# A change to a kernel

A Trainium2 kernel in Tile. Each change is traced through the code before it is run; then its result is given, and at the end why.

## The inputs

From the reference program:

~~~python
D_MODEL = 1024
BATCH = 1
SEQ = 1024
DEPTH = 1
CONV_W = D_MODEL
CONV_K = 3
M_HEADS = 8
M_V = D_MODEL
M_DV = M_V // M_HEADS
M_DK = M_DV // 2
M_QK = M_HEADS * M_DK
QK_CONV_K = 4
CHUNK = 64
P_HEADS = 8
N_KEYS = 128
N_EXPERTS = N_KEYS * N_KEYS
P_TOPK = 16
P_DQ = 256
P_DKH = P_DQ // 2
P_BLOCK = 128
EPS = 1e-6
_IN_SIZES = (CONV_W, CONV_W, CONV_W, M_QK, M_QK, M_V, M_V, M_HEADS, M_HEADS, D_MODEL, D_MODEL)
IN_WIDTH = sum(_IN_SIZES)
SPLIT_IDX = tuple(int(s) for s in np.cumsum(_IN_SIZES)[:-1])
kernel_name = "hybrid_conv_mlstm_peer_block"
_drawn_inputs = setup_inputs
def setup_inputs(seed: int = 0) -> dict:
    key = jax.random.key(seed)
    ks = jax.random.split(key, 24)
    L, D = DEPTH, D_MODEL
    def nrm(k, shape, scale):
        return jax.random.normal(k, shape, jnp.float32) * scale
    return {
        "x": nrm(ks[0], (BATCH, SEQ, D), 1.0),
        "c": nrm(ks[1], (BATCH, D), 1.0),
        "w_ada": nrm(ks[2], (L, D, 6 * D), 0.2 * D ** -0.5),
        "b_ada": nrm(ks[3], (L, 6 * D), 0.02),
        "norm1_pre": 1.0 + nrm(ks[4], (L, D), 0.05),
        "norm1_post": 1.0 + nrm(ks[5], (L, D), 0.05),
        "w_in": nrm(ks[6], (L, D, IN_WIDTH), D ** -0.5),
        "conv_a_w": nrm(ks[7], (L, CONV_K, CONV_W), CONV_K ** -0.5),
        "conv_qk_w": nrm(ks[8], (L, QK_CONV_K, 2 * M_QK), QK_CONV_K ** -0.5),
        "b_igate": nrm(ks[9], (L, M_HEADS), 0.1),
        "b_fgate": jnp.linspace(3.0, 6.0, M_HEADS, dtype=jnp.float32)[None, :] + nrm(ks[10], (L, M_HEADS), 0.1),
        "mh_norm_w": 1.0 + nrm(ks[11], (L, M_V), 0.05),
        "w_branch_a": nrm(ks[12], (L, CONV_W, D), CONV_W ** -0.5),
        "w_branch_m": nrm(ks[13], (L, M_V, D), M_V ** -0.5),
        "w_out": nrm(ks[14], (L, D, D), D ** -0.5),
        "norm2_pre": 1.0 + nrm(ks[15], (L, D), 0.05),
        "norm2_post": 1.0 + nrm(ks[16], (L, D), 0.05),
        "peer_wq": nrm(ks[17], (L, D, P_HEADS * P_DQ), D ** -0.5),
        "peer_subkeys": nrm(ks[18], (L, P_HEADS, 2, N_KEYS, P_DKH), P_DKH ** -0.5),
        "peer_u": nrm(ks[19], (L, N_EXPERTS, D), D ** -0.5),
        "peer_v": nrm(ks[20], (L, N_EXPERTS, D), D ** -0.5),
    }
def setup_inputs(seed=0):
    import zlib
    import numpy as np
    out = dict(_drawn_inputs(seed))
    spreads = {}
    factors = {'norm1_pre': 3.208,
     'norm1_post': 4.194,
     'b_igate': 200.0,
     'mh_norm_w': 7.074,
     'norm2_post': 8.0}
    for name, (base, spread) in spreads.items():
        noise = np.random.default_rng([zlib.crc32(name.encode()), seed]).standard_normal(out[name].shape)
        drawn = base * np.exp(spread * noise) if base else spread * noise
        out[name] = __import__('jax').numpy.asarray(drawn.astype(out[name].dtype))
    for name, factor in factors.items():
        out[name] = (out[name] * factor).astype(out[name].dtype)
    return out
~~~

## The kernel

This version passes the check below.

~~~python
from contextlib import ExitStack
import concourse.bass as bass
import concourse.tile as tile
from concourse import mybir
from concourse._compat import with_exitstack
F32 = mybir.dt.float32
F32R = mybir.dt.float32r
BF = mybir.dt.bfloat16
F16 = mybir.dt.float16
I32 = mybir.dt.int32
U32 = mybir.dt.uint32
U16 = mybir.dt.uint16
AF = mybir.ActivationFunctionType
OP = mybir.AluOpType
AX = mybir.AxisListType
PSUM = bass.MemoryType.PSUM
DRAM = bass.MemoryType.DRAM
T = 1024
D = 1024
ND = D // 128
TH = 512
NB = TH // 128
H = 8
DV = 128
NK = 128
TOPK = 16
EPS = 1e-6
NEG = -3.0e38
NG = 4
TD = T - 128 * NG
NBD = TD // 128
HD = 4
UGB = 5
LAG = 3
MAN = True
GSC = 4096.0
GRP = 4
RATE1 = 2.5
RATE2 = 2.6
CNT = [TOPK // (a + 1) for a in range(TOPK)]
OFF = [sum(CNT[:a]) for a in range(TOPK + 1)]
NCAND = OFF[TOPK]
DBG = {}
@with_exitstack
def block_kernel(ctx, tc, xT, cT, w_ada, b_ada, n1pre, n1post, w_in, w_if, conv_a, conv_qk, b_ig, b_fg,
                 mhw, w_a, w_m, w_out, n2pre, n2post, wq, skT, u_tab, v_tab, uT, out):
    nc = tc.nc
    V, S, G, PE = nc.vector, nc.scalar, nc.gpsimd, nc.tensor
    const = ctx.enter_context(tc.tile_pool(name="const", bufs=1))
    gp = ctx.enter_context(tc.tile_pool(name="gp", bufs=3))
    hp_ = ctx.enter_context(tc.tile_pool(name="hp", bufs=2))
    wp = ctx.enter_context(tc.tile_pool(name="wp", bufs=2))
    ps = ctx.enter_context(tc.tile_pool(name="ps", bufs=1, space=PSUM))
    dr = ctx.enter_context(tc.tile_pool(name="dr", bufs=1, space=DRAM))
    front = ExitStack()
    sp = front.enter_context(tc.tile_pool(name="sp", bufs=1))
    bigp = front.enter_context(tc.tile_pool(name="bigp", bufs=4))
    def dbg(name, ap):
        if name in DBG:
            nc.sync.dma_start(DBG[name], ap)
    def big(shape, dt, name):
        return bigp.tile(shape, dt, name=name, tag="big")
    def pj(shape=None, dt=F32):
        return ps.tile(shape or [128, TH], dt, name="pj", tag="pj", bufs=4)
    def pa(shape, dt=F32):
        return ps.tile(shape, dt, name="pa", tag="acc", bufs=2)
    def pm(shape, dt=F32):
        return ps.tile(shape, dt, name="pm", tag="pm", bufs=2)
    def col(src, n, name):
        t = const.tile([128, n], F32, name=name)
        nc.scalar.dma_start(t, src)
        return t
    ones = const.tile([128, 128], F32, name="ones")
    V.memset(ones, 1.0)
    diff = const.tile([128, 128], I32, name="diff")
    G.iota(diff, pattern=[[1, 128]], base=0, channel_multiplier=-1)
    ident = const.tile([128, 128], F32, name="ident")
    V.tensor_scalar(ident, diff, 0.0, None, op0=OP.is_equal)
    cmaskT = const.tile([128, 128], F32, name="cmaskT")
    V.tensor_scalar(cmaskT, diff, 0.0, 1.0e30, op0=OP.is_lt, op1=OP.mult)
    selh = const.tile([8, H, 64], F32, name="selh")
    V.tensor_copy(selh, ident[0:8, 0:8, None].to_broadcast([8, H, 64]))
    msk32 = const.tile([128, 32, 32], BF, name="msk32")
    G.iota(msk32, pattern=[[1, 32], [-1, 32]], base=0, channel_multiplier=0,
           allow_small_or_imprecise_dtypes=True)
    V.tensor_scalar(msk32, msk32, 0.0, None, op0=OP.is_equal)
    iota16 = const.tile([128, TOPK], BF, name="iota16")
    G.iota(iota16, pattern=[[1, TOPK]], base=0, channel_multiplier=0, allow_small_or_imprecise_dtypes=True)
    offs = const.tile([128, TOPK], BF, name="offs")
    dcnt = const.tile([128, TOPK], F32, name="dcnt")
    iota4 = const.tile([128, 128, 4], F16, name="iota4")
    G.iota(iota4, pattern=[[1, 128], [0, 4]], base=0, channel_multiplier=0, allow_small_or_imprecise_dtypes=True)
    qd = const.tile([128, 4, 32], I32, name="qd")
    G.iota(qd, pattern=[[0, 4], [1, 32]], base=128, channel_multiplier=-1)
    V.tensor_scalar(qd, qd, 31, None, op0=OP.bitwise_and)
    quad = const.tile([128, 128], F32, name="quad")
    V.tensor_scalar(quad, qd.rearrange("p a b -> p (a b)"), 0.0, None, op0=OP.is_equal)
    for a in range(TOPK):
        V.memset(offs[:, a:a + 1], float(OFF[a]))
        V.memset(dcnt[:, a:a + 1], float(128 * CNT[a - 1] if a else 0))
    c_sb = col(cT, ND, "c_sb")
    bada = col(b_ada, 48, "bada")
    n1pre_c = col(n1pre, ND, "n1pre_c")
    n1post_c = col(n1post, ND, "n1post_c")
    n2pre_c = col(n2pre, ND, "n2pre_c")
    n2post_c = col(n2post, ND, "n2post_c")
    mhw_c = col(mhw, ND, "mhw_c")
    ca_c = const.tile([128, ND, 3], F32, name="ca_c")
    nc.scalar.dma_start(ca_c, conv_a)
    cqk_c = const.tile([128, ND, 4], F32, name="cqk_c")
    nc.scalar.dma_start(cqk_c, conv_qk)
    big_c = const.tile([8, 1], F32, name="big_c")
    nc.scalar.dma_start(big_c, b_ig)
    bfg_c = const.tile([8, 1], F32, name="bfg_c")
    nc.scalar.dma_start(bfg_c, b_fg)
    mhw2 = const.tile([128, ND], F32, name="mhw2")
    V.tensor_scalar(mhw2, mhw_c, 0.5, None, op0=OP.mult)
    th = const.tile([128, ND], F32, name="cth")
    S.activation(th, c_sb, AF.Tanh, scale=0.5)
    csil = const.tile([128, ND], F32, name="csil")
    V.scalar_tensor_tensor(csil, th, 1.0, c_sb, op0=OP.add, op1=OP.mult)
    csm = const.tile([128, ND, 32], F32, name="csm")
    V.memset(csm, 0.0)
    V.tensor_scalar(csm[:, :, 0], csil, 0.5, None, op0=OP.mult)
    ada = const.tile([128, 48], F32, name="ada")
    def adaln(j0, j1):
        for j in range(j0, j1):
            w = big([128, ND, 512], F32, "wada")
            nc.sync.dma_start(w, w_ada[j])
            p = pj()
            for dc in range(ND):
                q = dc % 4
                PE.matmul(p[32 * q:32 * q + 32, :], csm[:, dc, :], w[:, dc, :], start=(dc < 4), stop=(dc >= 4),
                          tile_position=(0, 32 * q))
            r = sp.tile([128, 512], F32, name="adar", tag="t512", bufs=4)
            V.tensor_copy(r, p)
            p2 = pm([128, 4])
            for k in range(4):
                PE.matmul(p2[:, k:k + 1], r[:, 128 * k:128 * k + 128], ones[:, 0:1], start=True, stop=True)
            V.tensor_add(ada[:, 4 * j:4 * j + 4], p2, bada[:, 4 * j:4 * j + 4])
    sh1, g1, sh2, g2 = ada[:, 0:8], ada[:, 16:24], ada[:, 24:32], ada[:, 40:48]
    A1 = const.tile([128, ND], F32, name="A1")
    A2 = const.tile([128, ND], F32, name="A2")
    gw1 = const.tile([128, ND], F32, name="gw1")
    gw2 = const.tile([128, ND], F32, name="gw2")
    gw2q = const.tile([128, 256], F32, name="gw2q")
    adaln(0, 4)
    V.scalar_tensor_tensor(A1, ada[:, 8:16], 1.0, n1pre_c, op0=OP.add, op1=OP.mult)
    def diag(j, pool):
        dg = pool.tile([128, 128], F32, name="dg", tag="dg", bufs=1)
        V.tensor_scalar(dg, ident, gw2[:, j:j + 1], None, op0=OP.mult)
        return dg
    def ada_rest():
        adaln(4, 12)
        V.scalar_tensor_tensor(A2, ada[:, 32:40], 1.0, n2pre_c, op0=OP.add, op1=OP.mult)
        V.tensor_mul(gw1, g1, n1post_c)
        V.tensor_mul(gw2, g2, n2post_c)
        p = pm([128, 256])
        for j in range(ND):
            q = j // 2
            PE.matmul(p[32 * q:32 * q + 32, 128 * (j % 2):128 * (j % 2) + 128], ones[:, 0:32], diag(j, sp),
                      start=True, stop=True, tile_position=(0, 32 * q))
        V.tensor_copy(gw2q, p)
    bg, later, count = [], [], [0]
    def pump(n):
        if bg:
            bg[1] += n
            while bg and bg[1] >= 1:
                bg[1] -= 1
                if next(bg[0], None) is None:
                    bg.clear()
        count[0] += 1.0 / ND
        while later and later[0][0] <= count[0]:
            later.pop(0)[1]()
    def halves(src, fill=None):
        out_ = []
        for i in range(ND // HD):
            raw = wp.tile([128, HD, 128], F32, name="wr", tag="wr", bufs=5)
            if fill is None:
                nc.sync.dma_start(raw, src[:, HD * i:HD * i + HD, :])
            else:
                fill(raw, slice(HD * i, HD * i + HD))
            hi = wp.tile([128, HD, 128], F32R, name="wh", tag="wh", bufs=3)
            S.copy(hi, raw)
            lo = wp.tile([128, HD, 128], F32R, name="wl", tag="wl", bufs=3)
            V.tensor_sub(lo, raw, hi.bitcast(F32))
            out_.append((hi, lo))
        return out_
    def proj_w(w, x, n=TH):
        xh, xl = x
        p = pj([128, n])
        for dc in range(ND):
            wh, wl = (z[:, dc % HD, :] for z in w[dc // HD])
            PE.matmul(p, wh, xh[:, dc, :], start=(dc == 0), stop=False)
            PE.matmul(p, wh, xl[:, dc, :], start=False, stop=False)
            PE.matmul(p, wl, xh[:, dc, :], start=False, stop=(dc == ND - 1))
            pump(rate[0] / ND)
        return p
    def proj(src, x):
        return proj_w(halves(src), x)
    def rsqrt(o, s, scale, shape, tag, pool=sp):
        n = shape[0]
        m = pool.tile(shape, F32, name="rs_m", tag=tag, bufs=4 if tag == "t512" else 2)
        V.tensor_scalar(m, s, scale, EPS, op0=OP.mult, op1=OP.add)
        r = o
        S.activation(r, m, AF.Sqrt)
        V.reciprocal(r, r)
        t = pool.tile(shape, F32, name="rs_t", tag=tag, bufs=4 if tag == "t512" else 2)
        V.tensor_mul(t, r, r)
        V.tensor_mul(t, t, m)
        V.tensor_scalar(t, t, -0.5, 1.5, op0=OP.mult, op1=OP.add)
        V.tensor_mul(o, r, t)
    def rms_bcast(x):
        sq = big([128, ND, TH], F32, "sq")
        S.activation(sq, x, AF.Square)
        p = pj()
        for dc in range(ND):
            q = dc % 4
            PE.matmul(p[32 * q:32 * q + 32, :], ones[:, 0:32], sq[:, dc, :], start=(dc < 4), stop=(dc >= 4),
                      tile_position=(0, 32 * q))
        r = sp.tile([128, TH], F32, name="rstd", tag="rstd", bufs=1)
        S.copy(r, p)
        p = pj()
        PE.matmul(p, ones, r, start=True, stop=True)
        rsqrt(r, p, 1.0 / (32 * D), [128, TH], "t512")
        return r
    def norm_mod(x, A, sh, keep):
        r = rms_bcast(x)
        hi = hp_.tile([128, ND, TH], F32R, name="hhi", tag="h")
        lo = hp_.tile([128, ND, TH], F32R, name="hlo", tag="h")
        hf = big([128, ND, TH], F32, "hf") if keep else None
        for dc in range(ND):
            t = sp.tile([128, TH], F32, name="nm", tag="t512", bufs=4)
            V.scalar_tensor_tensor(t, x[:, dc, :], A[:, dc:dc + 1], r, op0=OP.mult, op1=OP.mult)
            f = hf[:, dc, :] if keep else t
            V.tensor_scalar(f, t, sh[:, dc:dc + 1], None, op0=OP.add)
            S.copy(hi[:, dc, :], f)
            V.tensor_sub(lo[:, dc, :], f, hi[:, dc, :].bitcast(F32))
        return (hi, lo), hf
    halo = const.tile([128, ND, 2], F32, name="halo")
    V.memset(halo, 0.0)
    halo_qk = const.tile([128, ND, 3], F32, name="halo_qk")
    V.memset(halo_qk, 0.0)
    m_car = const.tile([8, 1], F32, name="m_car")
    V.memset(m_car, 0.0)
    Cst = const.tile([128, H, DV + 1], F32, name="Cst")
    V.memset(Cst, 0.0)
    T_A, T_M, T_O, T_Q = w_a, w_m, w_out, wq
    x2n_d = dr.tile([T, D], F32, name="x2n_d")
    h2n_d = dr.tile([T, D], F32, name="h2n_d")
    def win(kind, j):
        base = {"c": 0, "b": 8, "x": 16, "q": 24, "k": 28, "v": 32, "o": 40, "ga": 48, "gm": 56}[kind]
        return w_in[base + j]
    def mixer(hf):
        x = big([128, ND, TH], F32, "xt")
        nc.sync.dma_start(x, xT[hf])
        h, _ = norm_mod(x, A1, sh1, False)
        qr = big([128, 8, TH], F32, "qr")
        qs = qr[:, 0:4, :]
        ipre, f, t2, b = (qr[0:8, 4 + k, :] for k in range(4))
        M = sp.tile([8, TH], F32, name="M", tag="t512", bufs=4)
        def fill(raw, sl):
            V.memset(raw, 0.0)
            nc.sync.dma_start(raw[:, :, 0:8], w_if[:, sl, 0:8])
            nc.sync.dma_start(raw[:, :, 32:40], w_if[:, sl, 8:16])
        pi = proj_w(halves(None, fill), h)
        V.tensor_scalar(ipre, pi[0:8], big_c, None, op0=OP.add)
        V.tensor_scalar(f, pi[32:40], bfg_c, None, op0=OP.add)
        S.activation(t2, f, AF.Abs)
        S.activation(t2, t2, AF.Exp, scale=-1.0)
        S.activation(t2, t2, AF.Ln, bias=1.0)
        V.scalar_tensor_tensor(f, f, 0.0, t2, op0=OP.min, op1=OP.subtract)
        chm = sp.tile([8, TH], F32, name="chm", tag="t512", bufs=4)
        V.memset(chm, 1.0)
        V.memset(chm[:, 0:TH:128], 0.0)
        V.tensor_tensor_scan(b, chm, f, 0.0, op0=OP.mult, op1=OP.add)
        a, tmp, d0 = ipre, f, t2
        V.tensor_sub(a, ipre, b)
        V.memset(d0, 0.0)
        V.tensor_copy(d0[:, 128:TH:128], b[:, 127:TH - 1:128])
        V.tensor_tensor_scan(M, d0, a, m_car, op0=OP.add, op1=OP.max)
        mp = sp.tile([8, NB], F32, name="mp")
        V.tensor_copy(mp[:, 0:1], m_car)
        V.tensor_add(mp[:, 1:NB], b[:, 127:TH - 1:128], M[:, 127:TH - 1:128])
        V.tensor_add(m_car, b[:, TH - 1:TH], M[:, TH - 1:TH])
        dec = sp.tile([8, NB], F32, name="dec")
        V.tensor_sub(dec, mp, M[:, 127:TH:128])
        S.activation(dec, dec, AF.Exp)
        r3 = lambda z: z.rearrange("p (c t) -> p c t", c=NB)
        pack = sp.tile([128, TH], F32, name="pack", tag="t512", bufs=4)
        V.memset(pack, 0.0)
        V.tensor_copy(pack[0:8], a)
        V.tensor_sub(r3(tmp), r3(a), M[:, 127:TH:128][:, :, None].to_broadcast([8, NB, 128]))
        S.activation(pack[32:40], tmp, AF.Exp)
        V.tensor_add(tmp, b, M)
        S.activation(pack[64:72], tmp, AF.Exp, scale=-1.0)
        ein = t2
        V.tensor_sub(r3(ein), mp[:, :, None].to_broadcast([8, NB, 128]), r3(M))
        S.activation(ein, ein, AF.Exp)
        Mr = b
        V.tensor_copy(Mr, M)
        pt = pj([128, NB, 128])
        for c in range(NB):
            PE.transpose(pt[:, c, :], pack[:, 128 * c:128 * c + 128], ident)
        pc = sp.tile([128, NB, 72], F32, name="pc", tag="pc", bufs=1)
        V.tensor_copy(pc, pt[:, :, 0:72])
        pd = pm([128, 4, NB])
        for hp in range(4):
            for s in range(2):
                PE.matmul(pd[64 * s:64 * s + 64, hp, :], selh[:, 2 * hp + s, :], dec, start=True, stop=True)
        decc = sp.tile([128, 4, NB], F32, name="decc", tag="decc", bufs=1)
        V.tensor_copy(decc, pd)
        qk = big([128, ND, TH], F32, "qk")
        for j in range(ND):
            p = proj(win("q", j) if j < 4 else win("k", j - 4), h)
            e = sp.tile([128, TH + 3], F32, name="cin", tag="t512", bufs=4)
            V.tensor_copy(e[:, 0:3], halo_qk[:, j, :])
            S.copy(e[:, 3:], p)
            V.tensor_copy(halo_qk[:, j, :], e[:, TH:])
            t = sp.tile([128, TH], F32, name="cacc", tag="t512", bufs=4)
            V.tensor_scalar(t, e[:, 0:TH], cqk_c[:, j, 0:1], None, op0=OP.mult)
            for k in range(1, 4):
                V.scalar_tensor_tensor(t, e[:, k:k + TH], cqk_c[:, j, k:k + 1], t, op0=OP.mult, op1=OP.add)
            S.activation(qk[:, j, :], t, AF.Tanh, scale=0.5)
            V.scalar_tensor_tensor(qk[:, j, :], qk[:, j, :], 1.0, t, op0=OP.add, op1=OP.mult)
            V.tensor_scalar(qk[:, j, :], qk[:, j, :], 0.5, None, op0=OP.mult)
            if j < 4:
                pe = pm([128, TH])
                for s in range(2):
                    PE.matmul(pe[64 * s:64 * s + 64], selh[:, 2 * j + s, :], ein, start=True, stop=True)
                V.scalar_tensor_tensor(qs[:, j, :], qk[:, j, :], 0.125, pe, op0=OP.mult, op1=OP.mult)
        v1 = big([128, NB, H, DV + 1], F32, "v1")
        V.memset(v1[:, :, :, DV:DV + 1], 1.0)
        for hd in range(H):
            p = proj(win("v", hd), h)
            t = sp.tile([128, TH], F32, name="vt", tag="t512", bufs=4)
            S.copy(t, p)
            p2 = pm([128, NB, 128])
            for c in range(NB):
                PE.transpose(p2[:, c, :], t[:, 128 * c:128 * c + 128], ident)
            V.tensor_copy(v1[:, :, hd, 0:DV], p2)
        nums = v1
        for c in range(NB):
            tsl = slice(128 * c, 128 * c + 128)
            W = sp.tile([128, H, 128], F32, name="W", tag="W", bufs=2)
            for g4 in range(2):
                p = pm([128, 4, 128])
                for k in range(4):
                    for s in range(2):
                        PE.matmul(p[64 * s:64 * s + 64, k, :], selh[:, 2 * k + g4, :], Mr[:, tsl],
                                  start=True, stop=True)
                for k in range(4):
                    hd = 2 * k + g4
                    V.scalar_tensor_tensor(W[:, 4 * g4 + k, :], p[:, k, :], pc[:, c, hd:hd + 1], cmaskT,
                                           op0=OP.subtract, op1=OP.max)
            S.activation(W, W, AF.Exp, scale=-1.0)
            for g4 in range(2):
                p = pm([128, 4, 128])
                for k in range(4):
                    o = 64 * g4
                    PE.matmul(p[:, k, :], qk[o:o + 64, 4 + k, tsl], qk[o:o + 64, k, tsl],
                              start=True, stop=True)
                V.scalar_tensor_tensor(W[:, 4 * g4:4 * g4 + 4, :], p, 0.125, W[:, 4 * g4:4 * g4 + 4, :],
                                       op0=OP.mult, op1=OP.mult)
            p = pm([128, 4, 128])
            for k in range(4):
                PE.transpose(p[:, k, :], qk[:, 4 + k, tsl], ident)
            kn = sp.tile([128, H, 64], F32, name="kn", tag="t512", bufs=4)
            V.tensor_mul(kn, p.rearrange("p k (a d) -> p (k a) d", a=2),
                         pc[:, c, 32:40][:, :, None].to_broadcast([128, H, 64]))
            pn = []
            for h0, h1 in ((0, 3), (3, 6), (6, 8)):
                p = pj([128, h1 - h0, DV + 1])
                for hd in range(h0, h1):
                    PE.matmul(p[:, hd - h0, :], W[:, 4 * (hd % 2) + hd // 2, :], v1[:, c, hd, :], start=True, stop=False)
                    PE.matmul(p[:, hd - h0, :], qs[:, hd // 2, tsl], Cst[:, hd, :],
                              start=False, stop=True)
                pn.append((h0, h1, p))
            for g2_ in range(2):
                p = pj([128, 2, DV + 1])
                for k in range(2):
                    for s in range(2):
                        hd = 4 * g2_ + 2 * k + s
                        PE.matmul(p[64 * s:64 * s + 64, k, :], kn[:, hd, :], v1[:, c, hd, :],
                                  start=True, stop=True)
                for k in range(2):
                    hp = 2 * g2_ + k
                    for s in range(2):
                        r = slice(64 * s, 64 * s + 64)
                        V.scalar_tensor_tensor(Cst[r, 2 * hp + s, :], Cst[r, 2 * hp + s, :], decc[r, hp, c:c + 1],
                                               p[r, k, :], op0=OP.mult, op1=OP.add)
            for h0, h1, p in pn:
                S.copy(nums[:, c, h0:h1, :], p)
        den = sp.tile([128, NB, H], F32, name="den", tag="den")
        S.activation(den, nums[:, :, :, DV], AF.Abs)
        V.tensor_max(den, den, pc[:, :, 64:72])
        V.reciprocal(den, den)
        ss = sp.tile([128, NB, H], F32, name="ss", tag="ss")
        for c in range(NB):
            sq = sp.tile([128, H, DV], F32, name="sqh", tag="W", bufs=2)
            V.tensor_mul(sq, nums[:, c, :, 0:DV], den[:, c, :, None].to_broadcast([128, H, DV]))
            V.tensor_copy(nums[:, c, :, 0:DV], sq)
            V.tensor_mul(sq, sq, sq)
            V.tensor_reduce(ss[:, c, :], sq, axis=AX.X, op=OP.add)
        fac = sp.tile([128, NB, H], F32, name="fac", tag="fac")
        rsqrt(fac, ss, 1.0 / DV, [128, NB, H], "rs32")
        for c in range(NB):
            V.tensor_mul(nums[:, c, :, 0:DV], nums[:, c, :, 0:DV], fac[:, c, :, None].to_broadcast([128, H, DV]))
        og = big([128, ND, TH], F32, "og")
        for j in range(ND):
            p = proj(win("o", j), h)
            S.activation(og[:, j, :], p, AF.Tanh, scale=0.5)
        ymh = big([128, ND, TH], F32R, "ymh")
        yml = big([128, ND, TH], F32R, "yml")
        for j in range(ND):
            p2 = pm([128, NB, 128])
            for c in range(NB):
                PE.transpose(p2[:, c, :], nums[:, c, j, 0:DV], ident)
            t = sp.tile([128, TH], F32, name="to", tag="t512", bufs=4)
            V.scalar_tensor_tensor(t, og[:, j, :], 1.0, p2.rearrange("p a b -> p (a b)"), op0=OP.add, op1=OP.mult)
            V.tensor_scalar(t, t, mhw2[:, j:j + 1], None, op0=OP.mult)
            S.copy(ymh[:, j, :], t)
            V.tensor_sub(yml[:, j, :], t, ymh[:, j, :].bitcast(F32))
        ym = (ymh, yml)
        if hf == 0:
            ada_rest()
        u = big([128, ND, TH], F32, "u")
        for j in range(ND):
            pg = proj(win("gm", j), h)
            t = sp.tile([128, TH], F32, name="tg2", tag="t512", bufs=4)
            S.activation(t, pg, AF.Tanh, scale=0.5)
            pa = proj(T_M[j], ym)
            V.scalar_tensor_tensor(u[:, j, :], t, 1.0, pa, op0=OP.add, op1=OP.mult)
        yah = big([128, ND, TH], F32R, "yah")
        yal = big([128, ND, TH], F32R, "yal")
        for j in range(ND):
            pcg = proj(win("c", j), h)
            e = sp.tile([128, TH + 3], F32, name="cin2", tag="t512", bufs=4)
            V.tensor_copy(e[:, 0:2], halo[:, j, :])
            S.copy(e[:, 2:TH + 2], pcg)
            px = proj(win("x", j), h)
            V.tensor_mul(e[:, 2:TH + 2], e[:, 2:TH + 2], px)
            V.tensor_copy(halo[:, j, :], e[:, TH:TH + 2])
            t = sp.tile([128, TH], F32, name="cacc2", tag="t512", bufs=4)
            V.tensor_scalar(t, e[:, 0:TH], ca_c[:, j, 0:1], None, op0=OP.mult)
            for k in range(1, 3):
                V.scalar_tensor_tensor(t, e[:, k:k + TH], ca_c[:, j, k:k + 1], t, op0=OP.mult, op1=OP.add)
            pb = proj(win("b", j), h)
            V.tensor_mul(t, t, pb)
            S.copy(yah[:, j, :], t)
            V.tensor_sub(yal[:, j, :], t, yah[:, j, :].bitcast(F32))
        ya = (yah, yal)
        for j in range(ND):
            pg = proj(win("ga", j), h)
            t = sp.tile([128, TH], F32, name="tg", tag="t512", bufs=4)
            S.activation(t, pg, AF.Tanh, scale=0.5)
            pa = proj(T_A[j], ya)
            V.scalar_tensor_tensor(t, t, 1.0, pa, op0=OP.add, op1=OP.mult)
            V.tensor_add(t, t, u[:, j, :])
            V.tensor_scalar(u[:, j, :], t, 0.5, None, op0=OP.mult)
        mxh = big([128, ND, TH], F32R, "mxh")
        mxl = big([128, ND, TH], F32R, "mxl")
        for j in range(ND):
            S.copy(mxh[:, j, :], u[:, j, :])
            V.tensor_sub(mxl[:, j, :], u[:, j, :], mxh[:, j, :].bitcast(F32))
        y = big([128, ND, TH], F32, "yT")
        for j in range(ND):
            p = proj(T_O[j], (mxh, mxl))
            S.copy(y[:, j, :], p)
        r = rms_bcast(y)
        x2 = big([128, ND, TH], F32, "x2")
        nc.sync.dma_start(x2, xT[hf])
        for j in range(ND):
            t = sp.tile([128, TH], F32, name="tx", tag="t512", bufs=4)
            V.scalar_tensor_tensor(t, y[:, j, :], gw1[:, j:j + 1], r, op0=OP.mult, op1=OP.mult)
            V.tensor_add(x2[:, j, :], x2[:, j, :], t)
        return x2
    def to_natural(src, dst, hf):
        for c in range(NB):
            n = sp.tile([128, D], F32, name="nat", tag="W", bufs=2)
            for g in range(2):
                p = pm([128, 4, 128])
                for k in range(4):
                    PE.transpose(p[:, k, :], src[:, 4 * g + k, 128 * c:128 * c + 128], ident)
                S.copy(n[:, 512 * g:512 * g + 512], p.rearrange("p a b -> p (a b)"))
            nc.sync.dma_start(dst[hf * TH + 128 * c:hf * TH + 128 * c + 128, :], n)
    def scores(h2, tv, ti):
        for j in range(2 * H):
            p = proj(T_Q[j], h2)
            q = sp.tile([128, TH], F32, name="qv", tag="t512", bufs=4)
            S.copy(q, p)
            sk = sp.tile([128, NK], F32, name="sk", tag="sk", bufs=2)
            nc.sync.dma_start(sk, skT[j])
            sc = pm([128, NB, NK])
            for c in range(NB):
                PE.matmul(sc[:, c, :], q[:, 128 * c:128 * c + 128], sk, start=True, stop=True)
            for c in range(NB):
                V.max(tv[:, c, j, 0:8], sc[:, c, :])
                V.max_index(ti[:, c, j, 0:8], tv[:, c, j, 0:8], sc[:, c, :])
                r = sp.tile([128, NK], F32, name="mr", tag="mr")
                V.match_replace(r, tv[:, c, j, 0:8], sc[:, c, :], NEG)
                V.max(tv[:, c, j, 8:16], r)
                V.max_index(ti[:, c, j, 8:16], tv[:, c, j, 8:16], r)
    def select(tv, ti, c):
        i_bf = sp.tile([128, 2 * H, TOPK], BF, name="i_bf", tag="i_bf")
        V.tensor_copy(i_bf, ti[:, c])
        s1, s2 = tv[:, c, 0::2, :], tv[:, c, 1::2, :]
        cd = sp.tile([128, H, NCAND], F32, name="cd", tag="cd")
        for a in range(8):
            V.tensor_add(cd[:, :, OFF[a]:OFF[a + 1]], s2[:, :, 0:CNT[a]],
                         s1[:, :, a:a + 1].to_broadcast([128, H, CNT[a]]))
        V.tensor_add(cd[:, :, OFF[8]:NCAND], s1[:, :, 8:16], s2[:, :, 0:1].to_broadcast([128, H, 8]))
        sv = sp.tile([128, H, TOPK], F32, name="sv", tag="sv")
        po = sp.tile([128, H, TOPK], U32, name="po", tag="po")
        for hd in range(H):
            V.max(sv[:, hd, 0:8], cd[:, hd, :])
            V.max_index(po[:, hd, 0:8], sv[:, hd, 0:8], cd[:, hd, :])
            r = sp.tile([128, NCAND], F32, name="mr2", tag="mr2")
            V.match_replace(r, sv[:, hd, 0:8], cd[:, hd, :], NEG)
            V.max(sv[:, hd, 8:16], r)
            V.max_index(po[:, hd, 8:16], sv[:, hd, 8:16], r)
        g = gp.tile([128, H, TOPK], F32, name="g", tag="g", bufs=NG)
        V.tensor_sub(g, sv, sv[:, :, 0:1].to_broadcast([128, H, TOPK]))
        S.activation(g, g, AF.Exp)
        gs = sp.tile([128, H], F32, name="gs", tag="gs")
        V.tensor_reduce(gs, g, axis=AX.X, op=OP.add)
        V.reciprocal(gs, gs)
        V.tensor_mul(g, g, gs[:, :, None].to_broadcast([128, H, TOPK]))
        N = H * TOPK
        pb = sp.tile([128, N], BF, name="pb", tag="pb")
        V.tensor_copy(pb, po.rearrange("p h k -> p (h k)"))
        pi = sp.tile([128, N], I32, name="pi", tag="pi")
        V.tensor_copy(pi, po.rearrange("p h k -> p (h k)"))
        di = sp.tile([128, H, TOPK], F32, name="di", tag="di")
        V.tensor_copy(di[:, :, 0:1], i_bf[:, 0::2, 0:1])
        V.tensor_sub(di[:, :, 1:], i_bf[:, 0::2, 1:], i_bf[:, 0::2, 0:TOPK - 1])
        V.tensor_add(di, di, dcnt[:, None, :].to_broadcast([128, H, TOPK]))
        h4 = lambda z: z.rearrange("p (h k) j -> p h k j", h=H)
        e1 = sp.tile([128, N], F32, name="e1", tag="e1")
        e2 = sp.tile([128, N], F32, name="e2", tag="e2")
        hh = N // 2
        for u in range(2):
            us, uh = slice(hh * u, hh * u + hh), slice(4 * u, 4 * u + 4)
            ge = sp.tile([128, hh, TOPK], F32, name="ge", tag="W", bufs=2)
            h4 = lambda z: z.rearrange("p (h k) j -> p h k j", h=4)
            V.tensor_tensor(ge, pb[:, us, None].to_broadcast([128, hh, TOPK]),
                            offs[:, None, :].to_broadcast([128, hh, TOPK]), op=OP.is_ge)
            V.tensor_mul(h4(ge), h4(ge), di[:, uh, None, :].to_broadcast([128, 4, TOPK, TOPK]))
            V.tensor_reduce(e2[:, us], ge, axis=AX.X, op=OP.add)
        ci = sp.tile([128, N], I32, name="ci", tag="ci")
        V.tensor_copy(ci, e2)
        c1 = sp.tile([128, N], I32, name="c1", tag="c1")
        V.tensor_scalar(c1, ci, 127, None, op0=OP.bitwise_and)
        V.tensor_copy(e1, c1)
        V.tensor_scalar(ci, ci, 7, None, op0=OP.logical_shift_right)
        bb = sp.tile([128, N], BF, name="bb", tag="bb")
        V.tensor_sub(bb, pi, ci)
        tm = sp.tile([128, N, TOPK], BF, name="tm", tag="W", bufs=2)
        V.tensor_tensor(tm, bb[:, :, None].to_broadcast([128, N, TOPK]),
                        iota16[:, None, :].to_broadcast([128, N, TOPK]), op=OP.is_equal)
        h4 = lambda z: z.rearrange("p (h k) j -> p h k j", h=H)
        V.tensor_mul(h4(tm), h4(tm), i_bf[:, 1::2, None, :].to_broadcast([128, H, TOPK, TOPK]))
        V.tensor_reduce(e2, tm, axis=AX.X, op=OP.add)
        return e1, e2, g
    class Gather:
        def __init__(self, t0, e1, e2, g):
            N = H * TOPK
            self.t0, self.g = t0, g
            ef = sp.tile([128, N], F32, name="ef", tag="ef")
            V.scalar_tensor_tensor(ef, e1, float(NK), e2, op0=OP.mult, op1=OP.add)
            self.ei = gp.tile([128, N], I32, name="ei", tag="ei", bufs=NG)
            V.tensor_copy(self.ei, ef)
            p = pm([128, 128])
            PE.transpose(p, ef, ident)
            self.eT = gp.tile([128, N], I32, name="eT", tag="eT", bufs=NG)
            V.tensor_copy(self.eT, p)
        def start(self):
            N, t0 = H * TOPK, self.t0
            self.h2n = gp.tile([128, D], F32, name="h2n", tag="h2n", bufs=1)
            nc.sync.dma_start(self.h2n, h2n_d[t0:t0 + 128, :])
            self.z = gp.tile([128, N], F32, name="z", tag="z", bufs=1)
        def weights(self):
            N = H * TOPK
            az = gp.tile([128, N], F32, name="az", tag="az", bufs=1)
            S.activation(az, self.z, AF.Gelu_apprx_tanh)
            V.tensor_mul(az, az, self.g.rearrange("p h k -> p (h k)"))
            p = pa([128, 128])
            PE.transpose(p, az, ident)
            self.aT = gp.tile([128, 128], F32, name="aT", tag="aT", bufs=2)
            V.tensor_copy(self.aT, p)
        def issue_v(self, t):
            vg = gp.tile([128, D], F32, name="vg", tag="ug", bufs=UGB)
            G.indirect_dma_start(out=vg, out_offset=None, in_=v_tab,
                                 in_offset=bass.IndirectOffsetOnAxis(ap=self.eT[:, t:t + 1], axis=0))
            return vg
        def use_v(self, t, vg):
            tau = t % 32
            if tau == 0:
                self.acc = pa([128, 256])
            if t % 16 == 0:
                self.dgm = gp.tile([128, 16, 32], F32, name="dgm", tag="dgm", bufs=1)
                V.tensor_mul(self.dgm, self.aT[:, t:t + 16, None].to_broadcast([128, 16, 32]),
                             msk32[:, tau:tau + 16, :])
            for q in range(4):
                PE.matmul(self.acc[32 * q:32 * q + 32, :], self.dgm[:, t % 16, :], vg[:, 256 * q:256 * q + 256],
                          start=(tau == 0), stop=(tau == 31), tile_position=(0, 32 * q))
            if tau == 31:
                finish_q(self.acc, self.t0 + t - 31)
        def issue_u(self, s):
            ug = gp.tile([128, D], F32, name="ug", tag="ug", bufs=UGB)
            G.indirect_dma_start(out=ug, out_offset=None, in_=u_tab,
                                 in_offset=bass.IndirectOffsetOnAxis(ap=self.ei[:, s:s + 1], axis=0))
            return ug
        def use_u(self, s, ug):
            V.tensor_tensor_reduce(out=ug, in0=ug, in1=self.h2n, scale=1.0, scalar=0.0, op0=OP.mult, op1=OP.add,
                                   accum_out=self.z[:, s:s + 1])
    def gather_stream(blocks):
        N = H * TOPK
        pend = []
        def step(use, s, tile_):
            pend.append((use, s, tile_))
            if len(pend) > LAG:
                u, a, b = pend.pop(0)
                u(a, b)
        def flush():
            while pend:
                u, a, b = pend.pop(0)
                u(a, b)
        blocks[0].start()
        for s in range(N):
            step(blocks[0].use_u, s, blocks[0].issue_u(s))
            yield 1
        flush()
        for b in range(NG):
            cur = blocks[b]
            cur.weights()
            new = blocks[b + 1] if b + 1 < NG else None
            if new:
                new.start()
            for s in range(N):
                step(cur.use_v, s, cur.issue_v(s))
                yield 1
                if new:
                    step(new.use_u, s, new.issue_u(s))
                    yield 1
            flush()
    def finish_q(y, t0):
        x2q = gp.tile([128, 256], F32, name="x2q", tag="x2q", bufs=1)
        o = gp.tile([128, 256], F32, name="oq", tag="oq", bufs=1)
        for q in range(4):
            nc.sync.dma_start(x2q[32 * q:32 * q + 32, :], x2n_d[t0:t0 + 32, 256 * q:256 * q + 256])
        sq = gp.tile([128, 1], F32, name="ssq", tag="ssq", bufs=2)
        S.activation(o, y, AF.Square, accum_out=sq)
        p = pa([128, 1])
        PE.matmul(p, quad, sq, start=True, stop=True)
        r = gp.tile([128, 1], F32, name="rf", tag="rf", bufs=2)
        rsqrt(r, p, 1.0 / D, [128, 1], "rsg", gp)
        V.scalar_tensor_tensor(o, y, r, gw2q, op0=OP.mult, op1=OP.mult)
        V.tensor_add(o, o, x2q)
        for q in range(4):
            nc.sync.dma_start(out[0, t0:t0 + 32, 256 * q:256 * q + 256], o[32 * q:32 * q + 32, :])
    NT = TD // 64
    G_d = dr.tile([NK // 2, 128, NT, 2, 64], F32, name="G_d")
    def gates_block(b, e1, e2, g):
        eT2 = sp.tile([128, 2, 128], F16, name="eT2", tag="eT2")
        for n, src in enumerate((e1, e2, g.rearrange("p h k -> p (h k)"))):
            p = pm([128, 128])
            PE.transpose(p, src, ident)
            if n < 2:
                V.tensor_copy(eT2[:, n], p)
        gT = sp.tile([128, 128], F32, name="gT", tag="gT")
        V.tensor_scalar(gT, p, GSC, None, op0=OP.mult)
        gb = sp.tile([128, 2, 128], F16, name="gb", tag="gb")
        V.tensor_copy(gb[:, 0], gT)
        V.tensor_sub(gT, gT, gb[:, 0])
        V.tensor_copy(gb[:, 1], gT)
        for q in range(2):
            st = [big([128, 64, 64], F32, "gst") for _ in range(2)]
            for t4 in range(16):
                tsl = slice(64 * q + 4 * t4, 64 * q + 4 * t4 + 4)
                oh = sp.tile([128, 4, 128, 4], F16, name="oh", tag="W", bufs=2)
                V.tensor_tensor(oh[:, 0:2], iota4[:, None, :, :].to_broadcast([128, 2, 128, 4]),
                                eT2[:, :, None, tsl].to_broadcast([128, 2, 128, 4]), op=OP.is_equal)
                V.tensor_mul(oh[:, 2:4], oh[:, 1:2].to_broadcast([128, 2, 128, 4]),
                             gb[:, :, None, tsl].to_broadcast([128, 2, 128, 4]))
                p = pj([128, 4, 128])
                for k in range(4):
                    for j in range(2):
                        PE.matmul(p[:, k, :], oh[:, 0, :, k], oh[:, 2 + j, :, k], start=(j == 0), stop=(j == 1))
                for hv in range(2):
                    S.activation(st[hv][:, :, 4 * t4:4 * t4 + 4].rearrange("p i t -> p t i"),
                                 p[:, :, 64 * hv:64 * hv + 64], AF.Copy, scale=1.0 / GSC)
            for hv in range(2):
                nc.sync.dma_start(
                    G_d[32 * hv:32 * hv + 32, :, 2 * b + q].rearrange("c p i t -> p c i t"),
                    st[hv].rearrange("p (c i) t -> p c i t", i=2))
    def dense(h2, t0, dp):
        hh, hl = (z[:, :, TH - TD:] for z in h2)
        acc = dp.tile([128, NBD, D], F32, name="dacc", bufs=1)
        vt = v_tab.rearrange("(a b) d -> b a d", b=NK)
        for g in range(NK // GRP):
            Aks, Vks = [], []
            for k in range(GRP):
                i2 = GRP * g + k
                if k % 2 == 0:
                    gt = dp.tile([128, NT, 2, 64], F32, name="gt", bufs=2)
                    nc.sync.dma_start(gt, G_d[i2 // 2])
                Vk = dp.tile([128, 2, D], F32R, name="Vk", bufs=6)
                for s in range(2):
                    ds_ = slice(512 * s, 512 * s + 512)
                    vr = wp.tile([128, 512], F32, name="vr", tag="wr", bufs=5)
                    nc.sync.dma_start(vr, vt[i2][:, ds_])
                    S.copy(Vk[:, 0, ds_], vr)
                    V.tensor_sub(Vk[:, 1, ds_], vr, Vk[:, 0, ds_].bitcast(F32))
                p = proj_w(halves(uT[i2]), (hh, hl), TD)
                a = dp.tile([128, TD], F32, name="a", bufs=3)
                S.activation(a, p, AF.Gelu_apprx_tanh)
                V.tensor_mul(a.rearrange("p (c t) -> p c t", t=64), a.rearrange("p (c t) -> p c t", t=64),
                             gt[:, :, k % 2, :])
                Ak = dp.tile([128, 2, TD], F32R, name="Ak", bufs=5)
                S.copy(Ak[:, 0, :], a)
                V.tensor_sub(Ak[:, 1, :], a, Ak[:, 0, :].bitcast(F32))
                Aks.append(Ak)
                Vks.append(Vk)
            for b in range(NBD):
                bs = slice(128 * b, 128 * b + 128)
                for s in range(2):
                    ds_ = slice(512 * s, 512 * s + 512)
                    p = pj()
                    for k in range(GRP):
                        A, Vk = Aks[k], Vks[k]
                        PE.matmul(p, A[:, 0, bs], Vk[:, 0, ds_], start=(k == 0), stop=False)
                        PE.matmul(p, A[:, 0, bs], Vk[:, 1, ds_], start=False, stop=False)
                        PE.matmul(p, A[:, 1, bs], Vk[:, 0, ds_], start=False, stop=(k == GRP - 1))
                        pump(rate[0] / ND)
                    if g == 0:
                        V.tensor_copy(acc[:, b, ds_], p)
                    else:
                        V.tensor_add(acc[:, b, ds_], acc[:, b, ds_], p)
        gw2b = dp.tile([128, D], F32, name="gw2b", tag="Vk", bufs=6)
        for s in range(2):
            p = pj()
            for k in range(4):
                PE.matmul(p[:, 128 * k:128 * k + 128], ones, diag(4 * s + k, dp), start=True, stop=True)
            S.copy(gw2b[:, 512 * s:512 * s + 512], p)
        for b in range(NBD):
            t1 = t0 + 128 * b
            x2n = gp.tile([128, D], F32, name="x2n", tag="ug", bufs=UGB)
            nc.sync.dma_start(x2n, x2n_d[t1:t1 + 128, :])
            o = gp.tile([128, D], F32, name="o", tag="ug", bufs=UGB)
            sq = dp.tile([128, 1], F32, name="ssd", tag="ssd", bufs=2)
            S.activation(o, acc[:, b, :], AF.Square, accum_out=sq)
            r = dp.tile([128, 1], F32, name="rd", tag="rd", bufs=2)
            rsqrt(r, sq, 1.0 / D, [128, 1], "rs1", dp)
            V.scalar_tensor_tensor(o, acc[:, b, :], r, gw2b, op0=OP.mult, op1=OP.mult)
            V.tensor_add(o, o, x2n)
            nc.sync.dma_start(out[0, t1:t1 + 128, :], o)
    def stage1(hf):
        x2 = mixer(hf)
        to_natural(x2, x2n_d, hf)
        h2, h2f = norm_mod(x2, A2, sh2, True)
        if hf * NB < NG:
            to_natural(h2f, h2n_d, hf)
        tv = sp.tile([128, NB, 2 * H, TOPK], F32, name="tv", tag="tv", bufs=1)
        ti = sp.tile([128, NB, 2 * H, TOPK], U16, name="ti", tag="ti", bufs=1)
        scores(h2, tv, ti)
        return h2, tv, ti
    rate = [0.0]
    h2, tv, ti = stage1(0)
    blocks = []
    def gather_of(c, tv=tv, ti=ti):
        e1, e2, g = select(tv, ti, c)
        blocks.append(Gather(128 * c, e1, e2, g))
    gather_of(0)
    later.extend((count[0] + 12 * c, lambda c=c: gather_of(c)) for c in range(1, NB))
    bg.extend([gather_stream(blocks), 0.0])
    rate[0] = RATE1
    h2, tv, ti = stage1(1)
    rate[0] = RATE2
    for b in range(NBD):
        gates_block(b, *select(tv, ti, b))
        pump(8 * RATE2)
    front.close()
    with tc.tile_pool(name="dp", bufs=1, reuse_waits="tile") as dp:
        if MAN:
            with tc.manual_schedule(engines={mybir.EngineType.PE}):
                dense(h2, 128 * NG, dp)
                pump(1 << 20)
        else:
            dense(h2, 128 * NG, dp)
            pump(1 << 20)
def host(np, inputs):
    a = {k: np.asarray(v) for k, v in inputs.items()}
    def cols(v, n):
        return np.ascontiguousarray(v.reshape(n, 128).T)
    def tiles(w, n=128):
        return np.ascontiguousarray(w.reshape(ND, 128, -1, n).transpose(2, 1, 0, 3))
    wi = a["w_in"][0]
    main = np.concatenate([wi[:, :6144], wi[:, 6160:]], axis=1)
    return {
        "xT": np.ascontiguousarray(a["x"][0].reshape(2, TH, ND, 128).transpose(0, 3, 2, 1)),
        "cT": cols(a["c"][0], ND),
        "w_ada": tiles(a["w_ada"][0], 512),
        "b_ada": cols(a["b_ada"][0], 48),
        "n1pre": cols(a["norm1_pre"][0], ND),
        "n1post": cols(a["norm1_post"][0], ND),
        "w_in": tiles(main),
        "w_if": np.ascontiguousarray(wi[:, 6144:6160].reshape(ND, 128, 16).transpose(1, 0, 2)),
        "conv_a": np.ascontiguousarray(a["conv_a_w"][0].reshape(3, ND, 128).transpose(2, 1, 0)),
        "conv_qk": np.ascontiguousarray(a["conv_qk_w"][0].reshape(4, ND, 128).transpose(2, 1, 0)),
        "b_ig": np.ascontiguousarray(a["b_igate"][0].reshape(H, 1)),
        "b_fg": np.ascontiguousarray(a["b_fgate"][0].reshape(H, 1)),
        "mhw": cols(a["mh_norm_w"][0], ND),
        "w_a": tiles(a["w_branch_a"][0]),
        "w_m": tiles(a["w_branch_m"][0]),
        "w_out": tiles(a["w_out"][0]),
        "n2pre": cols(a["norm2_pre"][0], ND),
        "n2post": cols(a["norm2_post"][0], ND),
        "wq": tiles(a["peer_wq"][0]),
        "skT": np.ascontiguousarray(a["peer_subkeys"][0].reshape(2 * H, NK, 128).transpose(0, 2, 1)),
        "u_tab": np.ascontiguousarray(a["peer_u"][0]),
        "v_tab": np.ascontiguousarray(a["peer_v"][0]),
        "uT": np.ascontiguousarray(a["peer_u"][0].reshape(NK, NK, ND, 128).transpose(1, 3, 2, 0)),
    }
def kernel(**inputs):
    import numpy as _np
    import concourse.bacc as _bacc
    import concourse.tile as _tile
    from concourse import mybir as _mybir
    from concourse.bass_utils import run_bass_kernel_spmd as _run
    nc = _bacc.Bacc("TRN2", target_bir_lowering=False, num_devices=1)
    arrays, args = {}, []
    for name, a in host(_np, inputs).items():
        arrays[f"in_{name}_dram"] = a
        args.append(nc.dram_tensor(f"in_{name}_dram", a.shape, _mybir.dt.from_np(a.dtype), kind="ExternalInput").ap())
    args.append(nc.dram_tensor("out_0_dram", (1, T, D), _mybir.dt.float32, kind="ExternalOutput").ap())
    with _tile.TileContext(nc) as tc:
        block_kernel(tc, *args)
    r = _run(nc, [arrays], core_ids=[0])
    return r.results[0]["out_0_dram"]
~~~

## The check

Each version is built for the chip and then run in the instruction-level simulator with its race detector on. The run must end, and the outputs must be finite and agree with the reference within bounds. A version can fail by a data race, a semaphore race, a deadlock, NaN or inf, wrong values, a read of memory that it has not written, or a refusal by the build. The simulator fills memory that was never written with NaN and refuses most reads of bytes that still belong to an earlier tile. Tile gives a tile its slot at its first write; tiles of one tag take their slots in the order in which the code first writes them, while other ready work may be reordered; a deadlock over slots is found when the kernel is built. The race detector takes semaphore waits and drains, with what follows from them, as order. Queue order serves between TensorE's matmuls and transposes, except in the row-tile case below; on another engine it does not order a compute instruction's write after an earlier compute instruction's read, whatever the distance. It also counts as data races, when nothing orders them, two engines on one PSUM bank and 32-partition quadrant, reads included; two matmuls from different row tiles of one tiling mode into one bank and quadrant; and two Pool instructions in which different Q7 cores both read or both write the same 16 partitions, the cores being counted from each operand's start partition. A wait on an engine's compute instruction covers its earlier compute instructions. Most reads of SBUF or PSUM bytes last written under another tensor's name are refused, padding included.

## Change 1, to the kernel above

~~~diff
--- before.py
+++ after.py
@@ -596,16 +596,16 @@
         def use_v(self, t, vg):
             tau = t % 32
             if tau == 0:
-                self.acc = pa([128, 256])
+                self.acc = pa([128, 257])
             if t % 16 == 0:
                 self.dgm = gp.tile([128, 16, 32], F32, name="dgm", tag="dgm", bufs=1)
                 V.tensor_mul(self.dgm, self.aT[:, t:t + 16, None].to_broadcast([128, 16, 32]),
                              msk32[:, tau:tau + 16, :])
             for q in range(4):
-                PE.matmul(self.acc[32 * q:32 * q + 32, :], self.dgm[:, t % 16, :], vg[:, 256 * q:256 * q + 256],
+                PE.matmul(self.acc[32 * q:32 * q + 32, 0:256], self.dgm[:, t % 16, :], vg[:, 256 * q:256 * q + 256],
                           start=(tau == 0), stop=(tau == 31), tile_position=(0, 32 * q))
             if tau == 31:
-                finish_q(self.acc, self.t0 + t - 31)
+                return finish_q(self.acc, self.t0 + t - 31)
         def issue_u(self, s):
             ug = gp.tile([128, D], F32, name="ug", tag="ug", bufs=UGB)
             G.indirect_dma_start(out=ug, out_offset=None, in_=u_tab,
@@ -617,15 +617,18 @@
     def gather_stream(blocks):
         N = H * TOPK
         pend = []
+        def pop():
+            u, a, b = pend.pop(0)
+            r = u(a, b)
+            if r is not None:
+                pend.append((lambda *_: r(), 0, 0))
         def step(use, s, tile_):
             pend.append((use, s, tile_))
-            if len(pend) > LAG:
-                u, a, b = pend.pop(0)
-                u(a, b)
+            while len(pend) > LAG:
+                pop()
         def flush():
             while pend:
-                u, a, b = pend.pop(0)
-                u(a, b)
+                pop()
         blocks[0].start()
         for s in range(N):
             step(blocks[0].use_u, s, blocks[0].issue_u(s))
@@ -644,21 +647,23 @@
                     step(new.use_u, s, new.issue_u(s))
                     yield 1
             flush()
-    def finish_q(y, t0):
+    def finish_q(acc, t0):
         x2q = gp.tile([128, 256], F32, name="x2q", tag="x2q", bufs=1)
         o = gp.tile([128, 256], F32, name="oq", tag="oq", bufs=1)
         for q in range(4):
             nc.sync.dma_start(x2q[32 * q:32 * q + 32, :], x2n_d[t0:t0 + 32, 256 * q:256 * q + 256])
         sq = gp.tile([128, 1], F32, name="ssq", tag="ssq", bufs=2)
+        y, p = acc[:, 0:256], acc[:, 256:257]
         S.activation(o, y, AF.Square, accum_out=sq)
-        p = pa([128, 1])
-        PE.matmul(p, quad, sq, start=True, stop=True)
-        r = gp.tile([128, 1], F32, name="rf", tag="rf", bufs=2)
-        rsqrt(r, p, 1.0 / D, [128, 1], "rsg", gp)
-        V.scalar_tensor_tensor(o, y, r, gw2q, op0=OP.mult, op1=OP.mult)
-        V.tensor_add(o, o, x2q)
-        for q in range(4):
-            nc.sync.dma_start(out[0, t0:t0 + 32, 256 * q:256 * q + 256], o[32 * q:32 * q + 32, :])
+        def rest():
+            PE.matmul(p, quad, sq, start=True, stop=True)
+            r = gp.tile([128, 1], F32, name="rf", tag="rf", bufs=2)
+            rsqrt(r, p, 1.0 / D, [128, 1], "rsg", gp)
+            V.scalar_tensor_tensor(o, y, r, gw2q, op0=OP.mult, op1=OP.mult)
+            V.tensor_add(o, o, x2q)
+            for q in range(4):
+                nc.sync.dma_start(out[0, t0:t0 + 32, 256 * q:256 * q + 256], o[32 * q:32 * q + 32, :])
+        return rest
     NT = TD // 64
     G_d = dr.tile([NK // 2, 128, NT, 2, 64], F32, name="G_d")
     def gates_block(b, e1, e2, g):
@@ -698,37 +703,38 @@
         hh, hl = (z[:, :, TH - TD:] for z in h2)
         acc = dp.tile([128, NBD, D], F32, name="dacc", bufs=1)
         vt = v_tab.rearrange("(a b) d -> b a d", b=NK)
+        gts, Aks, Vks = {}, {}, {}
+        def z_chunk(i2):
+            if i2 % 2 == 0:
+                gts[0] = dp.tile([128, NT, 2, 64], F32, name="gt", bufs=2)
+                nc.sync.dma_start(gts[0], G_d[i2 // 2])
+            Vk = Vks[i2] = dp.tile([128, 2, D], F32R, name="Vk", bufs=6)
+            for s in range(2):
+                ds_ = slice(512 * s, 512 * s + 512)
+                vr = wp.tile([128, 512], F32, name="vr", tag="wr", bufs=5)
+                nc.sync.dma_start(vr, vt[i2][:, ds_])
+                S.copy(Vk[:, 0, ds_], vr)
+                V.tensor_sub(Vk[:, 1, ds_], vr, Vk[:, 0, ds_].bitcast(F32))
+            p = proj_w(halves(uT[i2]), (hh, hl), TD)
+            a = dp.tile([128, TD], F32, name="a", bufs=3)
+            S.activation(a, p, AF.Gelu_apprx_tanh)
+            V.tensor_mul(a.rearrange("p (c t) -> p c t", t=64), a.rearrange("p (c t) -> p c t", t=64),
+                         gts[0][:, :, i2 % 2, :])
+            Ak = Aks[i2] = dp.tile([128, 2, TD], F32R, name="Ak", bufs=5)
+            S.copy(Ak[:, 0, :], a)
+            V.tensor_sub(Ak[:, 1, :], a, Ak[:, 0, :].bitcast(F32))
+        z_chunk(0)
         for g in range(NK // GRP):
-            Aks, Vks = [], []
-            for k in range(GRP):
-                i2 = GRP * g + k
-                if k % 2 == 0:
-                    gt = dp.tile([128, NT, 2, 64], F32, name="gt", bufs=2)
-                    nc.sync.dma_start(gt, G_d[i2 // 2])
-                Vk = dp.tile([128, 2, D], F32R, name="Vk", bufs=6)
-                for s in range(2):
-                    ds_ = slice(512 * s, 512 * s + 512)
-                    vr = wp.tile([128, 512], F32, name="vr", tag="wr", bufs=5)
-                    nc.sync.dma_start(vr, vt[i2][:, ds_])
-                    S.copy(Vk[:, 0, ds_], vr)
-                    V.tensor_sub(Vk[:, 1, ds_], vr, Vk[:, 0, ds_].bitcast(F32))
-                p = proj_w(halves(uT[i2]), (hh, hl), TD)
-                a = dp.tile([128, TD], F32, name="a", bufs=3)
-                S.activation(a, p, AF.Gelu_apprx_tanh)
-                V.tensor_mul(a.rearrange("p (c t) -> p c t", t=64), a.rearrange("p (c t) -> p c t", t=64),
-                             gt[:, :, k % 2, :])
-                Ak = dp.tile([128, 2, TD], F32R, name="Ak", bufs=5)
-                S.copy(Ak[:, 0, :], a)
-                V.tensor_sub(Ak[:, 1, :], a, Ak[:, 0, :].bitcast(F32))
-                Aks.append(Ak)
-                Vks.append(Vk)
+            for k in range(1, GRP + 1):
+                if GRP * g + k < NK:
+                    z_chunk(GRP * g + k)
             for b in range(NBD):
                 bs = slice(128 * b, 128 * b + 128)
                 for s in range(2):
                     ds_ = slice(512 * s, 512 * s + 512)
                     p = pj()
                     for k in range(GRP):
-                        A, Vk = Aks[k], Vks[k]
+                        A, Vk = Aks[GRP * g + k], Vks[GRP * g + k]
                         PE.matmul(p, A[:, 0, bs], Vk[:, 0, ds_], start=(k == 0), stop=False)
                         PE.matmul(p, A[:, 0, bs], Vk[:, 1, ds_], start=False, stop=False)
                         PE.matmul(p, A[:, 1, bs], Vk[:, 0, ds_], start=False, stop=(k == GRP - 1))
~~~

### Trace

1. The hunks, in order.
 - `use_v`: the accumulator grows from `pa([128, 256])` to `pa([128, 257])` (tag `acc`, 2 slots). The matmuls write columns 0:256, and `finish_q`'s result is returned.
 - `gather_stream`: new `pop`, which appends a returned callable to `pend`. `step` now loops with `while`, and `flush` uses `pop`.
 - `finish_q`: the separate `p = pa([128, 1])` becomes column 256 of the accumulator. The quad matmul, `rsqrt`, the two Vector operations and the output DMAs move into a deferred `rest`.
 - `dense`: the chunk body becomes `z_chunk(i2)`. `Aks`, `Vks`, `gts` are dicts, and chunk 4g+4 is issued before group g's output matmuls. Tags are `Vk` (6), `Ak` (5), `gt` (2), `a` (3), `wr`, `wh`, `wl`, `pj`.

2. Size and legality of the accumulator. 257 × 4 = 1028 bytes, inside one 2 KiB bank. The PSUM total stays at pj 4 + acc 2 + pm 2 = 8 banks. Column 256 starts at byte 1024, a multiple of 4. `scalar_tensor_tensor(o, y, r, gw2q)` still has one PSUM tensor input; `r` and `gw2q` are in SBUF. All are legal.

3. Does the quad matmul's `start=True` in the same bank destroy `y`? The Trainium skill's PSUM page says that such a matmul clears the written-bits of the whole bank over its quadrants, but not the data. The harm would come from a later accumulating matmul into columns 0:256. The last one of the group is tau = 31, with `stop=(tau == 31)`, and `finish_q` is called after the loop over q at that tau. The quad matmul also needs `sq`, which the Square activation makes from the finished `y`. Nothing accumulates into that bank afterwards; the slot's next group begins with `start=(tau == 0)` in every quadrant. Reading columns whose bits were cleared later in the bank also occurs in `adaln`, where four `start=True` matmuls fill `p2` before one read of all four; data survives there by the same rule.

4. Is there a bank conflict between TensorE writing column 256 and another engine reading `y`? ScalarE's `S.activation(o, y, AF.Square, accum_out=sq)` must complete before the quad matmul, since `sq` is that matmul's operand. VectorE's `rsqrt` reads `p`, which the matmul writes. The second read of `y` needs `r`, a result of `rsqrt`. The chain is ScalarE, TensorE, VectorE, one at a time. The final q matmuls are ordered before ScalarE by `y` itself. No row-tile pair arises: the accumulating matmuls all use row position 0 with K = 128, as does the full-array quad matmul.

5. `pop` and its order. At t = 31 with a `new` block, `pend` might hold [v31, u31, v32, u32]. `pop` runs v31, and `rest` is appended: [u31, v32, u32, rest], length 4. The `while` then pops u31, leaving 3. Two steps later v32 and u32 go, and `rest` runs on the third. Is `r` rebound before the lambda runs? Each `pop` call owns its `r`, so no. `rest` returns None, so the lambda appends nothing and the loop ends. `use_u` has no return, and `use_v` with tau < 31 returns None.

6. Does `flush` lose a `rest`? After v127 it finds `pend` non-empty because of the append and runs `rest` before leaving. `weights()` of the next block therefore comes after it. The last block flushes before the generator ends, and `pump(1 << 20)` drives it there. All 32-row pieces reach `out`.

7. Slots of `acc` under the delay. v32 first writes a second accumulator while the first waits for `rest`: two live, two slots. v64 needs the first one's slot, whose `rest` was issued about three steps after v31. At a block boundary the order is accumulator of t = 96, its `rest`, the `az` transpose, then the next accumulator; the transpose takes the slot left by t = 64, and the next takes a slot that one of these two frees. With PE in manual order, no PE instruction here waits on later PE work, directly or through another engine. No cycle.

8. Single-slot tiles `x2q` and `oq`. They are first written at `finish_q` and last read in `rest`, a few steps later; the next `finish_q` is 32 values of t away. `rf` and `ssq` have two slots each, and `rs_m` and `rs_t` share the two of tag `rsg`. `pend` holds at most four gathered tiles against `UGB = 5`, and a queued `rest` occupies an entry without a tile. At the tail of `dense`, three held tiles plus `x2n` and `o` make five, which fits.

9. `dense`, first group: `z_chunk(0)`, then chunks 1, 2, 3, 4, then outputs from 0 to 3. `Ak` live: 0 to 4, five of five. `Vk` live: five of six. Group 1: chunks 5 to 8; `Ak` 5 reuses the slot of 0, whose readers are group 0's output matmuls, earlier in PE's order. Chunk 5's projection matmuls do not need `Ak` 5, so PE does not stall on its own future. Group 15: chunks 61, 62, 63; same window. Group 31: k = 1 to 3 give 125 to 127, and 128 is stopped by `if GRP * g + k < NK`; the outputs read 124 to 127, all made.

10. Gate tile. `gts[0]` is replaced at each even i2. Chunk 4 loads `G_d[2]`, and chunk 5 reads the same tile with `i2 % 2` = 1. The old tile's readers, chunks 2 and 3, were issued before. Two slots suffice.

11. Do the dicts keep old tiles alive or change their tag? Tile releases a tile after its accessors; the passing code keeps `self.h2n` of earlier blocks with one slot. The explicit `name="Vk"` and `name="gt"` remain, and `col` shows that names, not the Python variable, separate tags (one variable `t`, many live constants). `gw2b` shares `Vk` after the last outputs.

12. `pj` with four slots: the extra projection comes before group outputs, freed by Gelu; each output `p` is freed by its own VectorE read into `acc`. The `g == 0` copy still initialises `acc`. The accumulation order over k is unchanged, so values match.

13. Weighing: no fault was found. The riskiest new access is the quad matmul into column 256 of a bank whose `y` is read again; `stop=(tau == 31)`, the dependence through `sq`, and clearing of bits only close it. The tightest count is five `Ak` tiles in five slots, closed by PE's order. The forecast is a pass.

Verdict before the run: it passes the check (chance of passing: 90 in 100).

### Result

The version passed the check.

## Why change 1 passed

A near version deadlocked:

~~~text
DeadlockException: Deadlock detected!
Tile x2q_13447 (needed by I-13449, InstDMACopy from kernel.py::654) is waiting for a slot of tag 'x2q' (without tag= or offset=, a tile's tag is its name) of pool 'gp' (bufs=1); all of that tag's slots are held by x2q_11373.
Tile h2n_17426 (needed by I-17427, InstDMACopy from kernel.py::580) is waiting for a slot of tag 'h2n' (without tag= or offset=, a tile's tag is its name) of pool 'gp' (bufs=1); all of that tag's slots are held by h2n_9893.
Tile pa_11447 (needed by I-11448, InstMatmult from kernel.py::659) is waiting for a slot of tag 'acc' of pool 'ps' (bufs=2); all of that tag's slots are held by pa_11395, pa_9961.
[cut]
~~~

From that version to this one:

~~~diff
--- before.py
+++ after.py
@@ -597,5 +597,5 @@
             tau = t % 32
             if tau == 0:
-                self.acc = pa([128, 256])
+                self.acc = pa([128, 257])
             if t % 16 == 0:
                 self.dgm = gp.tile([128, 16, 32], F32, name="dgm", tag="dgm", bufs=1)
@@ -603,5 +603,5 @@
                              msk32[:, tau:tau + 16, :])
             for q in range(4):
-                PE.matmul(self.acc[32 * q:32 * q + 32, :], self.dgm[:, t % 16, :], vg[:, 256 * q:256 * q + 256],
+                PE.matmul(self.acc[32 * q:32 * q + 32, 0:256], self.dgm[:, t % 16, :], vg[:, 256 * q:256 * q + 256],
                           start=(tau == 0), stop=(tau == 31), tile_position=(0, 32 * q))
             if tau == 31:
@@ -648,5 +648,5 @@
                     yield 1
             flush()
-    def finish_q(y, t0):
+    def finish_q(acc, t0):
         x2q = gp.tile([128, 256], F32, name="x2q", tag="x2q", bufs=1)
         o = gp.tile([128, 256], F32, name="oq", tag="oq", bufs=1)
@@ -654,7 +654,7 @@
             nc.sync.dma_start(x2q[32 * q:32 * q + 32, :], x2n_d[t0:t0 + 32, 256 * q:256 * q + 256])
         sq = gp.tile([128, 1], F32, name="ssq", tag="ssq", bufs=2)
+        y, p = acc[:, 0:256], acc[:, 256:257]
         S.activation(o, y, AF.Square, accum_out=sq)
         def rest():
-            p = pa([128, 1])
             PE.matmul(p, quad, sq, start=True, stop=True)
             r = gp.tile([128, 1], F32, name="rf", tag="rf", bufs=2)
~~~

The delicate place is the `acc` tag, two slots, now that `finish_q` is split. With `rest` deferred by `LAG`, one finished accumulator stays live until `rest` reads `y`, while `use_v` at the next `tau == 0` opens a second. Both slots are then taken.

In the near version `rest` also opened `p = pa([128, 1])`, a third tile of that tag. First writes of one tag follow code order, so the next accumulator took the second slot before `p`. The first accumulator cannot be released before `V.scalar_tensor_tensor(o, y, r, gw2q)`, which needs `r`, which needs `p`. The second cannot finish until its 32 values have gone, with its own `rest` behind. The message shows this: `pa_11447`, needed by an `InstMatmult`, waits for `acc`, held by `pa_11395` and `pa_9961`. The waits on `x2q` and `h2n` fit as consequences; the stuck `rest` holds `x2q`.

Here `y, p = acc[:, 0:256], acc[:, 256:257]` puts the sum in the bank already owned, so `rest` asks for no `acc` slot. The data survives `start=True` because it clears the bank's written-bits only (PSUM page), and the accumulation has ended at `tau == 31`. The slot rule comes from the check and the message.

On a chip. No chip run of this version is shown, and a pass in the simulator leaves that open.

The trace in hindsight. Step 7 decided it: "two live, two slots", with no third tile asked for; step 3 closed the other risk, the clearing of bits in a shared bank. Step 5's hypothetical queue is right: `step` pops whenever the length exceeds `LAG` = 3, so after v31 is popped three entries plus `rest` make four, as it says, and that count holds. Step 8 holds for `ug`: `pend` has at most four gathered tiles against `UGB = 5`, and since `step` leaves at most `LAG` entries and the `x2n` loop pumps nothing, at most three held tiles plus `x2n` and `o` make five. Step 9 misses a chunk: group 15 issues chunks 61 to 64, since `k` runs to `GRP`; its window of five `Ak` tiles is still right. The result settles that no slot cycle arises in `acc`, `Ak` or `ug`.

To carry over. When the tail of a step is deferred past the point where the next step opens its tile, count the live tiles of each tag, including any that the deferred part itself first writes while an older tile of that tag waits on it.
